# A change to a kernel

A Trainium2 kernel in Tile. Each change is traced through the code before it is run; then its result is given, and at the end why.

## The inputs

From the reference program:

~~~python
D_MODEL = 2048
BATCH = 1
SEQ = 256
DEPTH = 1
HEAD_DIM = 128
N_MIX_HEADS = D_MODEL // HEAD_DIM
A_HEADS = N_MIX_HEADS // 4
B_HEADS = (N_MIX_HEADS - A_HEADS) // 2
C_HEADS = N_MIX_HEADS - A_HEADS - B_HEADS
A_DK = HEAD_DIM
A_DV = HEAD_DIM
A_W = A_HEADS * A_DK
B_W = B_HEADS * HEAD_DIM
C_W = C_HEADS * HEAD_DIM
MIX_W = A_W + B_W + C_W
IN_SPLITS = [A_W, A_W, A_W, A_W, B_W, B_W, B_W, B_HEADS, C_W, C_W, C_W]
IN_COLS = sum(IN_SPLITS)
A_CHUNK = 64
B_Q_BLOCK = 128
C_BLOCK = 256
C_TOPK = 3
C_Q_BLOCK = 64
D_FF = 5632
CONV_W = 3
PLE_DIM = 256
EPS = 1e-6
TINY = 1e-30
NEG = -1e30
MIX_WIDTH = D_MODEL
ATTN_HEAD_DIM = 64
ATTN_WIDTH = MIX_WIDTH // 2
ATTN_HEADS = ATTN_WIDTH // ATTN_HEAD_DIM
DILATION_PATTERNS = ((128, 1), (512, 4), (2048, 16))
QBLK = 128
GLA_WIDTH = MIX_WIDTH - ATTN_WIDTH
GLA_HEADS = 4
GLA_KEY_WIDTH = GLA_WIDTH // 2
GLA_HEAD_DK = GLA_KEY_WIDTH // GLA_HEADS
GLA_HEAD_DV = GLA_WIDTH // GLA_HEADS
GLA_GATE_RANK = 16
GLA_GATE_TAU = 16.0
def setup_inputs(seed=0):
    out = dict(first_inputs(seed))
    for name, value in second_inputs(seed + 1).items():
        if name != "x":
            out[name + "_2"] = value
    return out
def setup_inputs(seed=0):
    import zlib
    import numpy as np
    out = dict(_drawn_inputs(seed))
    spreads = {}
    factors = {'attn_norm': 3.324,
     'fox_bf': 3.708,
     'hgrn_onorm': 7.82,
     'fox_qnorm': 8.0,
     'fox_knorm': 8.0,
     'moba_qnorm': 8.0,
     'moba_knorm': 8.0,
     'ffn_norm': 3.572,
     'conv_b': 8.0,
     'ple_norm': 200.0,
     'attn_norm_w_2': 4.369,
     'rel_bias_table_2': 13.458,
     'gla_gate_b_fwd_2': 6.519,
     'gla_gate_b_bwd_2': 6.834,
     'gla_norm_w_2': 22.958,
     'ffn_norm_w_2': 15.415,
     'final_norm_w_2': 22.344}
    for name, (base, spread) in spreads.items():
        noise = np.random.default_rng([zlib.crc32(name.encode()), seed]).standard_normal(out[name].shape)
        drawn = base * np.exp(spread * noise) if base else spread * noise
        out[name] = __import__('jax').numpy.asarray(drawn.astype(out[name].dtype))
    for name, factor in factors.items():
        out[name] = (out[name] * factor).astype(out[name].dtype)
    return out
~~~

## The kernel

This version passes the check below.

~~~python
import math
from contextlib import ExitStack
from itertools import count
import numpy as np
import concourse.bass as bass
import concourse.tile as tile
from concourse import mybir
from concourse._compat import with_exitstack
F32 = mybir.dt.float32
F32R = mybir.dt.float32r
AF = mybir.ActivationFunctionType
ALU = mybir.AluOpType
AX = mybir.AxisListType
P = 128
T = 256
D = 2048
KT = D // P
NCH = D // 512
FF = 5632
KG = 2
EPS = 1e-6
TINY = 1e-30
NEG = -1e30
W_IN_SIZES = dict(aq=512, af=512, ai=512, ag=512, bq=768, bk=768, bv=768, bf=6, cq=768, ck=768, cv=768)
W_IN_ORDER = ["af", "aq", "ai", "ag", "bf", "bq", "bk", "bv", "cq", "ck", "cv"]
W_IN_WIDTHS = [512, 512, 512, 512, 262, 512, 512, 512, 512, 512, 512, 512, 512, 256]
W_IN2_SIZES = dict(aq=1024, ak=1024, av=1024, gq=512, gk=512, gv=1024, gr=1024, glr=32)
W_IN2_ORDER = ["glr", "gk", "gq", "gv", "gr", "aq", "ak", "av"]
W_IN2_WIDTHS = [288] + [512] * 11 + [256]
W_D = [512] * 4
W_FF = [512] * 11
class Weight:
    def __init__(self, ap, kt, widths):
        self.ap, self.kt, self.widths = ap, kt, widths
        self.base = [0]
        for n in widths:
            self.base.append(self.base[-1] + kt * P * n)
    def block(self, c, g):
        n = self.widths[c]
        sz = P * KG * n
        o = self.base[c] + g * sz
        return self.ap[o : o + sz].rearrange("(p f) -> p f", p=P)
@with_exitstack
def two_blocks_kernel(ctx: ExitStack, tc: tile.TileContext, A: dict, out: bass.AP):
    nc = tc.nc
    sb = ctx.enter_context(tc.tile_pool(name="sb", bufs=1))
    ps = ctx.enter_context(tc.tile_pool(name="ps", bufs=4, space=bass.MemoryType.PSUM))
    dr = ctx.enter_context(tc.tile_pool(name="dr", bufs=1, space=bass.MemoryType.DRAM))
    uid = count()
    def new(shape, tag, bufs, dt=F32):
        return sb.tile(shape, dt, tag=tag, bufs=bufs, name=f"{tag}_{next(uid)}")
    def t4k(dt=F32):
        return new([P, 1024], "t4k", 4, dt)
    def t2k():
        return new([P, 512], "t2k", 8)
    def t1k():
        return new([P, T], "t1k", 6)
    def col(n):
        return new([P, n], f"col{n}", 8)
    def chunk_tile(dt=F32):
        return new([P, 2, 512], "pj", 8, dt)
    def psum(tag="tp"):
        return ps.tile([P, 512], F32, tag=tag, bufs=4, name=f"{tag}_{next(uid)}")
    act, dve, pe, pool = nc.scalar.activation, nc.vector, nc.tensor, nc.gpsimd
    W = {
        "in": Weight(A["w_in"], 16, W_IN_WIDTHS),
        "out": Weight(A["w_out"], 16, W_D),
        "gate": Weight(A["w_gate"], 16, W_FF),
        "up": Weight(A["w_up"], 16, W_FF),
        "down": Weight(A["w_down"], 44, W_D),
        "pgate": Weight(A["w_ple_gate"], 16, W_D),
        "pproj": Weight(A["w_ple_proj"], 2, W_D),
        "in2": Weight(A["w_in_2"], 16, W_IN2_WIDTHS),
        "out2": Weight(A["w_out_2"], 16, W_D),
        "gate2": Weight(A["w_gate_2"], 16, W_FF),
        "up2": Weight(A["w_up_2"], 16, W_FF),
        "down2": Weight(A["w_down_2"], 44, W_D),
    }
    loads, ahead = count(), [False]
    def load_weight(w, c, g):
        deep = ahead[0] and next(loads) % 7 > 2
        raw = new([P, KG * 512], "t4k", 4) if deep else new([P, KG * 512], "raw", 3)
        nc.sync.dma_start(raw[:, : KG * w.widths[c]], w.block(c, g))
        return raw
    ident = new([P, P], "ident", 1)
    nc.sync.dma_start(ident, A["ident"])
    gain0 = new([P, KT], "gain0", 1)
    nc.sync.dma_start(gain0, A["attn_norm"])
    h = [new([P, 2, 512], f"h{c}", 1) for c in range(NCH)]
    xv = A["x"].rearrange("(m p) d -> p m d", p=P)
    early = []
    for o, n in ((0, 256), (256, 256), (512, 512), (1024, 512), (1536, 512)):
        nc.sync.dma_start(h[o // 512][:, :, o % 512 : o % 512 + n], xv[:, :, o : o + n])
        if len(early) < 3:
            early.append(load_weight(W["in"], 0, len(early)))
    cols = new([P, A["cols"].shape[1]], "cols", 1)
    nc.sync.dma_start(cols, A["cols"])
    G_FFN, G_PLE, G_ATTN2, G_FFN2 = (cols[:, 16 * i : 16 * i + 16] for i in range(4))
    CONV = [cols[:, 64 + 44 * i : 108 + 44 * i] for i in range(3)]
    CONVB = cols[:, 196:240]
    FQN, FKN, MQN, MKN = (cols[:, 240 + i : 241 + i] for i in range(4))
    mhalf = new([P, 16], "mhalf", 1)
    dve.memset(mhalf, -0.5)
    def split_weight(w, c, g, tiles=None):
        n = KG * w.widths[c]
        raw = early.pop(0) if early else load_weight(w, c, g)
        hi, lo = tiles or (new([P, KG * 512], "whi", 3, F32R), new([P, KG * 512], "wlo", 3, F32R))
        with tc.high_priority():
            act(hi[:, :n], raw[:, :n], AF.Copy)
            dve.tensor_tensor(lo[:, :n], raw[:, :n], hi[:, :n].bitcast(F32), op=ALU.subtract)
        return hi, lo
    side, tick = [], [0]
    def add_side(gen, after=0):
        side.append([tick[0] + after, gen])
    def pump(width=2):
        tick[0] += 1
        for entry in [e for e in side if e[0] <= tick[0]][:width]:
            wait = next(entry[1], None)
            if wait is None:
                side.remove(entry)
            else:
                entry[0] = tick[0] + wait
    def three_products(o, xhi, xlo, m, wh, wl, first, last):
        tok = slice(m * P, (m + 1) * P)
        pe.matmul(o, xhi[:, tok], wh, start=first, stop=False)
        pe.matmul(o, xhi[:, tok], wl, start=False, stop=False)
        pe.matmul(o, xlo[:, tok], wh, start=False, stop=last)
    def product(w, c, xs, k0=0, order=None, width=2):
        n = w.widths[c]
        acc = [psum("acc"), psum("acc")]
        groups = order if order is not None else list(range(len(xs) // KG))
        for gi, g in enumerate(groups):
            while any(x is None for x in xs[g * KG : g * KG + KG]):
                pump()
            hi, lo = split_weight(w, c, k0 // KG + g)
            for j in range(KG):
                xhi, xlo = xs[g * KG + j]
                first = gi == 0 and j == 0
                last = gi == len(groups) - 1 and j == KG - 1
                wh, wl = hi[:, j * n : (j + 1) * n], lo[:, j * n : (j + 1) * n]
                for m in range(2):
                    three_products(acc[m][:, :n], xhi, xlo, m, wh, wl, first, last)
            pump(width)
        return acc
    def stationary(src, tag, scale=None):
        hi = new([P, T], tag, 32, F32R)
        lo = new([P, T], tag, 32, F32R)
        if scale is None:
            act(hi, src, AF.Copy)
            dve.tensor_tensor(lo, src, hi.bitcast(F32), op=ALU.subtract)
        else:
            act(hi, src, AF.Copy, scale=scale)
            dve.scalar_tensor_tensor(lo, src, scale, hi.bitcast(F32), ALU.mult, ALU.subtract)
        return hi, lo
    def transpose_pair(views, dst=None):
        t = psum() if dst is None else dst
        for m, v in enumerate(views):
            pe.transpose(t[:, m * P : (m + 1) * P], v, ident)
        return t[:, :T]
    def norm_chunk(c, g, st):
        for kk in range(4):
            if kk == 2:
                yield 1
            k = c * 4 + kk
            t = transpose_pair([h[c][:, m, kk * P : (kk + 1) * P] for m in range(2)])
            st.xs[k] = stationary(t, "xT", g[:, k : k + 1])
        for m in range(2):
            junk = t2k()
            act(junk, h[c][:, m], AF.Square, accum_out=st.ssq[:, m, c : c + 1])
        if c == NCH - 1:
            token_r(st)
    class NormState:
        def __init__(self):
            self.ssq = new([P, 2, NCH], "ssq", 2)
            self.xs = [None] * KT
            self.r = new([P, 2], "r2", 2)
    def rsqrt_mean(ss, n, count_):
        ms = new([P, 16], "ms", 4)
        r = new([P, 16], "rs", 8)
        dve.tensor_scalar(ms[:, :n], ss, 1.0 / count_, EPS, ALU.mult, ALU.add)
        pool.tensor_tensor(r[:, :n], ms[:, :n], mhalf[:, :n], op=ALU.pow)
        return r[:, :n]
    def token_r(st):
        ss = new([P, 2], "ss2", 2)
        dve.tensor_reduce(ss, st.ssq, AX.X, ALU.add)
        ms = new([P, 2], "ms2", 2)
        dve.tensor_scalar(ms, ss, 1.0 / D, EPS, ALU.mult, ALU.add)
        pool.tensor_tensor(st.r, ms, mhalf[:, :2], op=ALU.pow)
    def evacuate(acc, r, n=512, func=AF.Copy, dst=None):
        t = chunk_tile() if dst is None else dst
        for m in range(2):
            act(t[:, m, :n], acc[m][:, :n], func, scale=r[:, m : m + 1])
        return t
    def load_const(name, n, tag):
        t = new([P, n], tag, 1, A[name].dtype)
        nc.sync.dma_start(t[:, : A[name].shape[1]], A[name])
        return t
    def load_matrix(name, n, tag):
        src = A[name]
        t = new([P, n], tag, 1, F32R)
        w = src.shape[1]
        for o in range(0, w, 1024):
            e = min(o + 1024, w)
            raw = new([P, KG * 512], "raw", 3)
            nc.sync.dma_start(raw[:, : e - o], src[:, o:e])
            dve.tensor_copy(t[:, o:e], raw[:, : e - o])
        return t
    def load_row(ap, n, tag, bufs):
        t = new([P, n], tag, bufs)
        nc.sync.dma_start(t[:, : ap.shape[0]], ap.partition_broadcast(P))
        return t
    st = NormState()
    for c in range(NCH):
        add_side(norm_chunk(c, gain0, st))
    xs, r = st.xs, st.r
    lbl = new([P, 4], "lbl", 1)
    nc.sync.dma_start(lbl, A["lb_logits"])
    sm = new([P, 4], "sm", 1)
    rc = new([P, 4], "smr", 1)
    dve.tensor_tensor(sm, lbl, lbl, op=ALU.subtract)
    act(sm, sm, AF.Exp)
    dve.reciprocal(rc, sm)
    dve.tensor_tensor(sm, sm, rc, op=ALU.mult)
    dve.tensor_tensor(sm, sm, sm, op=ALU.subtract)
    lb, oml = t2k(), t2k()
    def lower_bounds():
        t = psum()
        for j in range(4):
            pe.matmul(t[:, j * P : (j + 1) * P], sm[:, j : j + 1].broadcast_to([P, P]), ident, start=True, stop=True)
        act(lb, t, AF.Copy)
        act(oml, t, AF.Copy, scale=-1.0, bias=1.0)
        yield 1
    mix = [None] * KT
    w = W["in"]
    v3 = lambda t: t.rearrange("p (m n) -> p m n", m=2)
    bc2 = lambda t: t[:, None, :].broadcast_to([P, 2, 512])
    for _ in range(3):
        pump(1)
    add_side(lower_bounds(), 5)
    acc = product(w, 0, xs, width=1)
    negr = new([P, 2], "negr", 1)
    dve.tensor_scalar(negr, r, -1.0, None, ALU.mult)
    hm = load_matrix("hg_m", 1152, "cm")
    hmask = load_const("hg_mask", 896, "cmask")
    onorm = load_row(A["hgrn_onorm"], P, "onorm", 1)
    umat = hm[:, 1024:1152].bitcast(F32)
    ones = new([P, P], "ones", 1)
    dve.memset(ones, 1.0)
    foxmask = load_const("fox_mask", 384, "foxmask")
    fbf = load_row(A["fox_bf"], 6, "fbf", 1)
    f, s = v3(t4k()), v3(t4k())
    hk = chunk_tile()
    for m in range(2):
        act(f[:, m], acc[m], AF.Sigmoid, scale=r[:, m : m + 1])
        act(hk[:, m], acc[m], AF.Sigmoid, scale=negr[:, m : m + 1])
    dve.tensor_tensor(hk, hk, bc2(oml), op=ALU.mult)
    dve.tensor_tensor(f, f, bc2(oml), op=ALU.mult)
    dve.tensor_tensor(f, f, bc2(lb), op=ALU.add)
    dve.tensor_scalar(f, f, TINY, None, ALU.max)
    dve.tensor_scalar(s, f, 2.0**-60, 2.0**50, ALU.is_lt, ALU.mult)
    dve.scalar_tensor_tensor(f, s, 1.0, f, ALU.max, ALU.mult)
    act(f, f, AF.Ln)
    dve.scalar_tensor_tensor(f, s, -50.0 * math.log(2.0) * 2.0**-50, f, ALU.mult, ALU.add)
    ghi, glo = chunk_tile(F32R), chunk_tile(F32R)
    act(ghi, f, AF.Copy)
    dve.tensor_tensor(glo, f, ghi.bitcast(F32), op=ALU.subtract)
    def hgrn_head(hh):
        hs = slice(hh * P, (hh + 1) * P)
        kx = None
        o_sb = new([P, 2, P], "t1k", 6)
        ss = col(2)
        for m in range(2):
            lv = 1 - m
            xi = 7 * m
            qk = psum()
            pe.transpose(qk[:, 0:P], hq[:, m, hs], ident)
            pe.transpose(qk[:, P : 2 * P], hk[:, m, hs], ident)
            e = t4k().rearrange("p (l t) -> p l t", l=8)
            for half in range(2):
                d = psum()
                cs = slice(m * P + half * 512, m * P + (half + 1) * 512)
                pe.matmul(d, ghi[:, m, hs], hm[:, cs], start=True, stop=False)
                pe.matmul(d, glo[:, m, hs], hm[:, cs], start=False, stop=True)
                act(e[:, half * 4 : half * 4 + 4], d.rearrange("p (l t) -> p l t", l=4), AF.Exp)
            qh = t4k().rearrange("p (l t) -> p l t", l=8)
            qs, ks = (slice(0, 8), slice(0, 7)) if m else (slice(1, 8), slice(0, 8))
            qb = qk[:, None, 0:P].broadcast_to([P, qs.stop - qs.start, P])
            kb = qk[:, None, P : 2 * P].broadcast_to([P, ks.stop - ks.start, P])
            dve.tensor_tensor(qh[:, qs], e[:, qs], qb, op=ALU.mult)
            dve.tensor_tensor(e[:, ks], e[:, ks], kb, op=ALU.mult)
            if m == 0:
                kx = new([P, P], "kx", 4)
                dve.tensor_copy(kx, e[:, 0])
            yield 2
            ap0, ap1 = psum(), psum()
            for l in range(7):
                dst = (ap0 if l < 4 else ap1)[:, (l % 4) * P : (l % 4 + 1) * P]
                pe.matmul(dst, e[:, lv + l], qh[:, lv + l], start=True, stop=True)
            if m == 1:
                pe.matmul(ap1[:, 3 * P : 4 * P], kx, qh[:, xi], start=True, stop=True)
                ax = new([P, P], "kx", 4)
                act(ax, ap1[:, 3 * P : 4 * P], AF.Copy)
            am = t4k()
            dve.tensor_tensor(am[:, :512], ap0, hmask[:, :512], op=ALU.mult)
            dve.tensor_tensor(am[:, 512:896], ap1[:, :384], hmask[:, 512:896], op=ALU.mult)
            at = new([P, P], "at", 4)
            dve.tensor_reduce(at, am[:, :896].rearrange("p (l t) -> p t l", l=7), AX.X, ALU.add)
            junk = new([P, P], "at", 4)
            dg = col(1)
            dve.scalar_tensor_tensor(junk, hq[:, m, hs], 1.0, hk[:, m, hs], ALU.mult, ALU.mult, accum_out=dg)
            yield 2
            ops = psum()
            pe.matmul(ops[:, :P], at, hv[:, m, hs], start=True, stop=m == 0)
            if m == 1:
                pe.matmul(ops[:, :P], ax, hv[:, 0, hs], start=False, stop=True)
            dve.scalar_tensor_tensor(o_sb[:, m], hv[:, m, hs], dg, ops[:, :P], ALU.mult, ALU.add)
            junk = new([P, P], "at", 4)
            act(junk, o_sb[:, m], AF.Square, accum_out=ss[:, m : m + 1])
        ro = rsqrt_mean(ss, 2, P)
        yield 1
        for m in range(2):
            dve.scalar_tensor_tensor(o_sb[:, m], o_sb[:, m], ro[:, m : m + 1], hg[:, m, hs], ALU.mult, ALU.mult)
        yield 2
        mix[hh] = stationary(transpose_pair([o_sb[:, m] for m in range(2)]), "hid")
    hq = evacuate(product(w, 1, xs), r, func=AF.Silu)
    hv = evacuate(product(w, 2, xs), r)
    for hh in range(4):
        add_side(hgrn_head(hh), 6 * hh)
    hg = evacuate(product(w, 3, xs), r, func=AF.Silu)
    for hh in range(4):
        gs = hg[:, :, hh * P : (hh + 1) * P]
        dve.tensor_tensor(gs, gs, onorm[:, None, :].broadcast_to([P, 2, P]), op=ALU.mult)
    def head_norm(t, o, n):
        nh = n // P
        v = t[:, :, o : o + n].rearrange("p m (h d) -> p m h d", d=P)
        sq = t4k()[:, : 2 * n].rearrange("p (m h d) -> p m h d", m=2, d=P)
        dve.tensor_tensor(sq, v, v, op=ALU.mult)
        ss = col(8)
        dve.tensor_reduce(ss[:, : 2 * nh].rearrange("p (m h) -> p m h", m=2), sq, AX.X, ALU.add)
        rr = rsqrt_mean(ss[:, : 2 * nh], 2 * nh, P).rearrange("p (m h) -> p m h", m=2)
        for m in range(2):
            dve.tensor_tensor(v[:, m], v[:, m], rr[:, m, :, None].broadcast_to([P, nh, P]), op=ALU.mult)
    def softmax_rows(lg, parts):
        nm, sm, rc = col(2), col(2), col(2)
        for m, (a, b) in enumerate(parts):
            dve.tensor_reduce(nm[:, m : m + 1], lg[:, a:b], AX.X, ALU.max, negate=True)
            act(lg[:, a:b], lg[:, a:b], AF.Exp, bias=nm[:, m : m + 1], accum_out=sm[:, m : m + 1])
        dve.reciprocal(rc, sm)
        for m, (a, b) in enumerate(parts):
            dve.tensor_scalar(lg[:, a:b], lg[:, a:b], rc[:, m : m + 1], None, ALU.mult)
    def causal_weights(pts, i, qv, kv, gq, gk, make_bias):
        sub, btile = make_bias()
        qT, kT = t1k(), t1k()
        act(qT, transpose_pair(qv), AF.Copy, scale=gq)
        act(kT, transpose_pair(kv), AF.Copy, scale=gk)
        yield 1
        sp = psum()
        pe.matmul(sp[:, 0:P], qT[:, 0:P], kT[:, 0:P], start=True, stop=True)
        pe.matmul(sp[:, P : 3 * P], qT[:, P:T], kT, start=True, stop=True)
        lg = t2k()
        dve.scalar_tensor_tensor(
            lg[:, :384], sp[:, :384], P**-0.5, btile[:, :384], ALU.mult, ALU.subtract if sub else ALU.add
        )
        softmax_rows(lg, ((0, P), (P, 384)))
        yield 2
        pt = psum()
        for j in range(3):
            pe.transpose(pt[:, j * P : (j + 1) * P], lg[:, j * P : (j + 1) * P], ident)
        pts[i] = t2k()
        act(pts[i][:, :384], pt[:, :384], AF.Copy)
    def causal_values(pts, i, vv, idx):
        while pts[i] is None:
            yield 1
        o = psum()
        pe.matmul(o[:, 0:P], vv[0], pts[i][:, 0:P], start=True, stop=True)
        pe.matmul(o[:, P:T], vv[0], pts[i][:, P:T], start=True, stop=False)
        pe.matmul(o[:, P:T], vv[1], pts[i][:, T : 3 * P], start=False, stop=True)
        mix[idx] = stationary(o[:, :T], "hid")
    def tiles_of(t, o):
        return [t[:, m, o : o + P] for m in range(2)]
    c4 = evacuate(product(w, 4, xs), r, 262)
    lf = new([P, 2, 6], "lf", 1)
    dve.tensor_tensor(lf, c4[:, :, 0:6], fbf[:, None, 0:6].broadcast_to([P, 2, 6]), op=ALU.add)
    fa = new([P, 2, 6], "lfa", 1)
    dve.scalar_tensor_tensor(fa, lf, -1.0, lf, ALU.mult, ALU.min)
    act(fa, fa, AF.Exp)
    act(fa, fa, AF.Ln, bias=1.0)
    dve.scalar_tensor_tensor(lf, lf, 0.0, fa, ALU.min, ALU.subtract)
    head_norm(c4, 6, 256)
    fcum = new([P, 2, 6], "fcum", 1)
    def fox_cumsum():
        yield 1
        t = psum()
        pe.matmul(t[:, 0:6], umat, lf[:, 0], start=True, stop=True)
        pe.matmul(t[:, 6:12], ones, lf[:, 0], start=True, stop=False)
        pe.matmul(t[:, 6:12], umat, lf[:, 1], start=False, stop=True)
        dve.tensor_copy(fcum, t[:, 0:12].rearrange("p (m h) -> p m h", m=2))
    add_side(fox_cumsum())
    c5 = evacuate(product(w, 5, xs), r)
    head_norm(c5, 0, 512)
    c6 = evacuate(product(w, 6, xs), r)
    head_norm(c6, 0, 512)
    def fox_bias(hh):
        fb = psum()
        lb0 = lf[:, 0, hh : hh + 1].broadcast_to([P, P])
        lb1 = lf[:, 1, hh : hh + 1].broadcast_to([P, P])
        pe.matmul(fb[:, 0:P], lb0, umat, start=True, stop=True)
        pe.matmul(fb[:, P:T], lb0, ones, start=True, stop=False)
        pe.matmul(fb[:, P:T], lb1, umat, start=False, stop=True)
        bt = t2k()
        for m, (a, b) in enumerate(((0, P), (P, 384))):
            dve.scalar_tensor_tensor(
                bt[:, a:b], fb[:, : b - a], fcum[:, m, hh : hh + 1], foxmask[:, a:b], ALU.subtract, ALU.add
            )
        return True, bt
    def fox_weights(hh):
        q = tiles_of(c4, 6 + hh * P) if hh < 2 else tiles_of(c5, (hh - 2) * P)
        k = tiles_of(c6, hh * P) if hh < 4 else tiles_of(c7, (hh - 4) * P)
        add_side(causal_weights(fw_, hh, q, k, FQN, FKN, lambda: fox_bias(hh)), 4)
    fw_ = [None] * 6
    for hh in range(4):
        fox_weights(hh)
    c7 = evacuate(product(w, 7, xs), r)
    head_norm(c7, 0, 256)
    for hh in range(2):
        add_side(causal_values(fw_, hh, tiles_of(c7, 256 + hh * P), 4 + hh), 1)
    for hh in range(4, 6):
        fox_weights(hh)
    c8 = evacuate(product(w, 8, xs), r)
    for hh in range(2, 6):
        add_side(causal_values(fw_, hh, tiles_of(c8, (hh - 2) * P), 4 + hh), 1)
    def moba_bias(hh):
        bt = new([P, 384], "mbias", 2)
        nc.sync.dma_start(bt, A["moba_bias"][hh])
        return False, bt
    def moba_weights(hh):
        q = tiles_of(c9, hh * P) if hh < 4 else tiles_of(c10, (hh - 4) * P)
        k = tiles_of(c10, 256 + hh * P) if hh < 2 else tiles_of(c11, (hh - 2) * P)
        add_side(causal_weights(mw, hh, q, k, MQN, MKN, lambda: moba_bias(hh)), 4)
    mw = [None] * 6
    c9 = evacuate(product(w, 9, xs), r)
    head_norm(c9, 0, 512)
    c10 = evacuate(product(w, 10, xs), r)
    head_norm(c10, 0, 512)
    for hh in range(2):
        moba_weights(hh)
    c11 = evacuate(product(w, 11, xs), r)
    head_norm(c11, 0, 512)
    for hh in range(2, 6):
        moba_weights(hh)
    c12 = evacuate(product(w, 12, xs), r)
    for hh in range(4):
        add_side(causal_values(mw, hh, tiles_of(c12, hh * P), 10 + hh), 1)
    c13 = evacuate(product(w, 13, xs), r, 256)
    for hh in range(4, 6):
        add_side(causal_values(mw, hh, tiles_of(c13, (hh - 4) * P), 10 + hh), 1)
    def add_to_h(c, acc):
        for m in range(2):
            dve.tensor_tensor(h[c][:, m], h[c][:, m], acc[m], op=ALU.add)
    def residual_norm(w, xin, g, order=None):
        st = NormState()
        for c in range(NCH):
            add_to_h(c, product(w, c, xin, order=order if c == 0 else None))
            add_side(norm_chunk(c, g, st), 1)
        return st.xs, st.r
    ahead[0] = True
    xs, r = residual_norm(W["out"], mix, G_FFN)
    def conv_unit(u, xs, r):
        gt = evacuate(product(W["gate"], u, xs), r)
        ut = evacuate(product(W["up"], u, xs), r)
        def hidden(kk):
            i = u * 4 + kk
            t = psum()
            fs = slice(kk * P, (kk + 1) * P)
            tg = transpose_pair([gt[:, m, fs] for m in range(2)], t)
            tu = transpose_pair([ut[:, m, fs] for m in range(2)], t[:, T:])
            cv = t1k()
            act(cv, tg, AF.Identity, scale=CONV[2][:, i : i + 1], bias=CONVB[:, i : i + 1])
            dve.scalar_tensor_tensor(cv[:, 1:], tg[:, : T - 1], CONV[1][:, i : i + 1], cv[:, 1:], ALU.mult, ALU.add)
            dve.scalar_tensor_tensor(cv[:, 2:], tg[:, : T - 2], CONV[0][:, i : i + 1], cv[:, 2:], ALU.mult, ALU.add)
            act(cv, cv, AF.Gelu_apprx_tanh)
            dve.tensor_tensor(cv, cv, tu, op=ALU.mult)
            return stationary(cv, "hid")
        return hidden
    def swiglu_unit(u, xs, r):
        sg = evacuate(product(W["gate2"], u, xs), r, func=AF.Silu)
        acc = product(W["up2"], u, xs)
        for m in range(2):
            dve.scalar_tensor_tensor(sg[:, m], acc[m], r[:, m : m + 1], sg[:, m], ALU.mult, ALU.mult)
        def hidden(kk):
            return stationary(transpose_pair([sg[:, m, kk * P : (kk + 1) * P] for m in range(2)]), "hid")
        return hidden
    def fill(hid, o, hidden):
        yield 1
        for kk in range(4):
            hid[o + kk] = hidden(kk)
            yield 1
    def ffn(unit, down, xs, r, g):
        groups = [(0, 1), (2, 3), (4, 5), (6, 7), (8, 9), (10,)]
        prev = None
        st = NormState() if g is not None else None
        def drain(u0, hid, last):
            if last and g is None:
                return final_rows(down, u0, hid)
            for c in range(NCH):
                add_to_h(c, product(down, c, hid, k0=u0 * 4))
                if last:
                    add_side(norm_chunk(c, g, st), 1)
        for us in groups:
            hid = [None] * (4 * len(us))
            for i, u in enumerate(us):
                add_side(fill(hid, 4 * i, unit(u, xs, r)))
            if prev is not None:
                drain(*prev, False)
            prev = (us[0], hid)
        drain(*prev, True)
        return (st.xs, st.r) if g is not None else None
    xs, r = ffn(conv_unit, W["down"], xs, r, G_PLE)
    pt = v3(t2k())
    nc.sync.dma_start(pt, A["p"].rearrange("(m p) d -> p m d", p=P))
    px = [None, None]
    def ple_input():
        for k in range(2):
            px[k] = stationary(transpose_pair([pt[:, m, k * P : (k + 1) * P] for m in range(2)]), "hid")
            yield 1
    add_side(ple_input())
    st = NormState()
    for c in range(NCH):
        acc = product(W["pgate"], c, xs)
        sg = chunk_tile()
        for m in range(2):
            act(sg[:, m], acc[m], AF.Sigmoid, scale=r[:, m : m + 1])
        acc = product(W["pproj"], c, px)
        for m in range(2):
            dve.tensor_tensor(sg[:, m], sg[:, m], acc[m], op=ALU.mult)
            dve.tensor_tensor(h[c][:, m], h[c][:, m], sg[:, m], op=ALU.add)
        add_side(norm_chunk(c, G_ATTN2, st), 1)
    xs, r = st.xs, st.r
    tbl = new([33, 16], "tbl", 1)
    dve.memset(tbl, 1.0)
    nc.sync.dma_start(tbl[0:32], A["rel_bias_table_2"])
    oh = new([33, 512], "t2k", 8)
    nc.sync.dma_start(oh, A["mod_onehot"])
    vdr = dr.tile([16, 512], F32, name="vdr")
    def mod_bias_rows():
        yield 1
        vps = psum()
        pe.matmul(vps[0:16], tbl, oh, start=True, stop=True)
        vec = new([16, 512], "t2k", 8)
        act(vec, vps[0:16], AF.Copy)
        nc.sync.dma_start(vdr, vec)
    add_side(mod_bias_rows())
    ahead[0] = False
    mix = [None] * KT
    w = W["in2"]
    gm = load_matrix("gla_m", 1152, "cm")
    gmask = load_const("gla_mask", 896, "cmask")
    gw = new([17, 2, 512], "t4k", 4)
    nc.sync.dma_start(gw, A["gla_w"])
    c0 = evacuate(product(w, 0, xs), r, 288)
    rq = new([P, 2], "rq", 1)
    dve.tensor_scalar(rq, r, P**-0.5, None, ALU.mult)
    la = [None, None]
    def gla_gate(dd):
        lrt = new([17, T], "lrt", 2)
        dve.memset(lrt, 1.0)
        yield 1
        t = psum()
        for m in range(2):
            pe.transpose(t[0:16, m * P : (m + 1) * P], c0[:, m, dd * 16 : dd * 16 + 16], ident)
        dve.tensor_copy(lrt[0:16], t[0:16, :T])
        yield 1
        z, e = v3(t4k()), v3(t4k())
        for m in range(2):
            zp = psum()
            pe.matmul(zp, lrt[:, m * P : (m + 1) * P], gw[:, dd], start=True, stop=True)
            act(z[:, m], zp, AF.Copy)
        dve.scalar_tensor_tensor(e, z, -1.0, z, ALU.mult, ALU.min)
        act(e, e, AF.Exp)
        act(e, e, AF.Ln, bias=1.0)
        dve.scalar_tensor_tensor(z, z, 0.0, e, ALU.min, ALU.subtract)
        ghi, glo = chunk_tile(F32R), chunk_tile(F32R)
        act(ghi, z, AF.Copy)
        dve.tensor_tensor(glo, z, ghi.bitcast(F32), op=ALU.subtract)
        la[dd] = ghi, glo
    for dd in range(2):
        add_side(gla_gate(dd), 2 * dd)
    def split_evacuate(c, lo, hi):
        acc = product(w, c, xs)
        t = chunk_tile()
        for (a, b), (scale, func) in (((0, 256), lo), ((256, 512), hi)):
            for m in range(2):
                act(t[:, m, a:b], acc[m][:, a:b], func, scale=scale[:, m : m + 1])
        return t
    def gla_weights(pts, hh):
        hs = slice(hh * P, (hh + 1) * P)
        kv_ = tiles_of(c0, 32 + hh * P) if hh < 2 else tiles_of(c1, (hh - 2) * P)
        qv_ = tiles_of(c1, 256 + hh * P) if hh < 2 else tiles_of(c2, (hh - 2) * P)
        yield 3
        at = pts[hh] = t2k()
        cross0 = t1k()
        for m in range(2):
            qk = psum()
            pe.transpose(qk[:, 0:P], qv_[m], ident)
            pe.transpose(qk[:, P:T], kv_[m], ident)
            ig, il, ix, ineg = (0, 1, 2, 3) if m else (2, 3, 1, 0)
            ea = t4k().rearrange("p (d l t) -> p d l t", d=2, l=4)
            qa = t4k().rearrange("p (d l t) -> p d l t", d=2, l=4)
            qs, ks = (slice(0, 3), slice(1, 4)) if m else (slice(1, 4), slice(0, 4))
            for dd in range(2):
                d = psum()
                cs = slice(dd * 512 + m * P, dd * 512 + m * P + 384)
                pe.matmul(d[:, :384], la[dd][0][:, m, hs], gm[:, cs], start=True, stop=False)
                pe.matmul(d[:, :384], la[dd][1][:, m, hs], gm[:, cs], start=False, stop=True)
                e, q_ = ea[:, dd], qa[:, dd]
                d3 = d[:, :384].rearrange("p (l t) -> p l t", l=3)
                act(e[:, 1 - m : 4 - m], d3, AF.Exp)
                act(e[:, ineg], d3[:, 1 - m], AF.Exp, scale=-1.0)
                dve.tensor_tensor(q_[:, qs], e[:, qs], qk[:, None, 0:P].broadcast_to([P, 3, P]), op=ALU.mult)
                kb = qk[:, None, P:T].broadcast_to([P, ks.stop - ks.start, P])
                dve.tensor_tensor(e[:, ks], e[:, ks], kb, op=ALU.mult)
            yield 2
            ap_ = psum()
            for dd in range(2):
                b = dd * T
                pe.matmul(ap_[:, b : b + P], ea[:, dd, ineg], qa[:, dd, ig], start=True, stop=True)
                pe.matmul(ap_[:, b + P : b + T], ea[:, dd, il], qa[:, dd, il], start=True, stop=True)
            am = t2k()
            dve.tensor_tensor(am, ap_, gmask[:, :512], op=ALU.mult)
            dve.tensor_reduce(at[:, m * P : (m + 1) * P], am.rearrange("p (l t) -> p t l", l=4), AX.X, ALU.add)
            if m == 0:
                act(cross0[:, 0:P], ea[:, 0, ix], AF.Copy)
                act(cross0[:, P:T], qa[:, 1, ix], AF.Copy)
            else:
                cp = psum()
                pe.matmul(cp[:, 0:P], cross0[:, 0:P], qa[:, 0, ix], start=True, stop=True)
                pe.matmul(cp[:, P:T], ea[:, 1, ix], cross0[:, P:T], start=True, stop=True)
                act(at[:, T:512], cp[:, :T], AF.Copy)
            yield 1
    def gla_values(pts, hh, vt, vo, gt, go):
        while pts[hh] is None:
            yield 1
        at = pts[hh]
        vm = [vt[:, m, vo : vo + T] for m in range(2)]
        ss = col(2)
        os_ = new([P, 2, T], "t2k", 8)
        for m in range(2):
            o = psum()
            pe.matmul(o[:, :T], at[:, m * P : (m + 1) * P], vm[m], start=True, stop=False)
            cross = at[:, T : 3 * P] if m else at[:, 3 * P : 512]
            pe.matmul(o[:, :T], cross, vm[1 - m], start=False, stop=True)
            act(os_[:, m], o[:, :T], AF.Copy)
            junk = t1k()
            act(junk, os_[:, m], AF.Square, accum_out=ss[:, m : m + 1])
        ro = rsqrt_mean(ss, 2, T)
        for m in range(2):
            dve.scalar_tensor_tensor(
                os_[:, m], os_[:, m], ro[:, m : m + 1], gt[:, m, go : go + T], ALU.mult, ALU.mult
            )
        yield 2
        for j in range(2):
            mix[8 + 2 * hh + j] = stationary(
                transpose_pair([os_[:, m, j * P : (j + 1) * P] for m in range(2)]), "hid"
            )
    def gain(t, o, hh):
        g = load_row(A["gla_norm_w_2"][hh * T : (hh + 1) * T], 384, "mbias", 2)
        v = t[:, :, o : o + T]
        dve.tensor_tensor(v, v, g[:, None, :T].broadcast_to([P, 2, T]), op=ALU.mult)
    copy_r, copy_rq, silu_r = (r, AF.Copy), (rq, AF.Copy), (r, AF.Silu)
    c1 = split_evacuate(1, copy_r, copy_rq)
    gw_ = [None] * 4
    add_side(gla_weights(gw_, 0))
    add_side(gla_weights(gw_, 1))
    c2 = split_evacuate(2, copy_rq, copy_r)
    add_side(gla_weights(gw_, 2))
    add_side(gla_weights(gw_, 3))
    c3 = split_evacuate(3, copy_r, copy_r)
    c4 = split_evacuate(4, copy_r, silu_r)
    gain(c4, 256, 0)
    add_side(gla_values(gw_, 0, c2, 256, c4, 256), 1)
    c5 = split_evacuate(5, silu_r, silu_r)
    gain(c5, 0, 1)
    gain(c5, 256, 2)
    add_side(gla_values(gw_, 1, c3, 0, c5, 0), 1)
    add_side(gla_values(gw_, 2, c3, 256, c5, 256), 1)
    c6 = split_evacuate(6, silu_r, copy_r)
    gain(c6, 0, 3)
    add_side(gla_values(gw_, 3, c4, 0, c6, 0), 1)
    def mod_at(hp, which):
        o = which * 1024 + hp * P + 256
        return mc[o // 512], o % 512
    def mod_weights(all_pts, hp):
        (qc, qo), (kc, ko) = mod_at(hp, 0), mod_at(hp, 1)
        qT, kT = t1k(), t1k()
        act(qT, transpose_pair(tiles_of(qc, qo)), AF.Copy)
        act(kT, transpose_pair(tiles_of(kc, ko)), AF.Copy)
        yield 1
        pts = all_pts[hp] = chunk_tile()
        sps = [psum(), psum()]
        for m in range(2):
            for a in range(2):
                rows = slice(a * 64, a * 64 + 64)
                pe.matmul(
                    sps[a][:, m * T : (m + 1) * T], qT[rows, m * P : (m + 1) * P], kT[rows], start=True, stop=True
                )
        lgs = []
        for a in range(2):
            hh = hp * 2 + a
            bt = new([P, 384], "mbias", 2)
            row = vdr[hh : hh + 1, :]
            nc.sync.dma_start(bt, bass.AP(row.tensor, row.offset, [[1, P], [1, 384]]))
            lg = t2k()
            for m in range(2):
                ms = slice(m * T, (m + 1) * T)
                dve.scalar_tensor_tensor(
                    lg[:, ms], sps[a][:, ms], 0.125, bt[:, m * P : m * P + T][:, ::-1], ALU.mult, ALU.add
                )
            softmax_rows(lg, ((0, T), (T, 512)))
            lgs.append(lg)
        yield 2
        for a in range(2):
            pt = psum()
            for kb in range(2):
                for m in range(2):
                    pe.transpose(
                        pt[:, kb * T + m * P : kb * T + (m + 1) * P],
                        lgs[a][:, m * T + kb * P : m * T + (kb + 1) * P],
                        ident,
                    )
            act(pts[:, a], pt, AF.Copy)
    def mod_values(all_pts, hp):
        while all_pts[hp] is None:
            yield 1
        pts = all_pts[hp]
        vc, vo = mod_at(hp, 2)
        o = psum()
        for kb in range(2):
            for a in range(2):
                pe.matmul(
                    o[a * 64 : a * 64 + 64, :T],
                    vc[:, kb, vo + a * 64 : vo + a * 64 + 64],
                    pts[:, a, kb * T : (kb + 1) * T],
                    start=kb == 0,
                    stop=kb == 1,
                )
        mix[hp] = stationary(o[:, :T], "hid")
    mc = [c6]
    for c in (7, 8):
        mc.append(split_evacuate(c, copy_r, copy_r))
    pw = [None] * 8
    for hp in range(2):
        add_side(mod_weights(pw, hp))
    mc.append(split_evacuate(9, copy_r, copy_r))
    for hp in range(2, 6):
        add_side(mod_weights(pw, hp))
    mc.append(split_evacuate(10, copy_r, copy_r))
    for hp in range(2):
        add_side(mod_values(pw, hp), 1)
    for hp in range(6, 8):
        add_side(mod_weights(pw, hp))
    mc.append(split_evacuate(11, copy_r, copy_r))
    for hp in range(2, 6):
        add_side(mod_values(pw, hp), 1)
    mc.append(evacuate(product(w, 12, xs), r, 256))
    for hp in range(6, 8):
        add_side(mod_values(pw, hp), 1)
    ahead[0] = True
    xs, r = residual_norm(W["out2"], mix, G_FFN2, order=[4, 5, 6, 7, 0, 1, 2, 3])
    def final_rows(down, u0, hid):
        ahead[0] = False
        ov = out.rearrange("(m p) d -> m p d", p=P)
        tags = [("pj", 8)] * 8 + [("t4k", 4)] * 4 + [("whi", 3)] * 2 + [("wlo", 3)] * 2
        store = [new([P, KG * 512], t, n, F32R) for t, n in tags]
        blocks, gains = {}, []
        while any(x is None for x in hid):
            pump()
        for m in range(2):
            ss = new([P, NCH], "ssf", 2)
            for c in range(NCH):
                acc = psum("acc")
                if m == 0:
                    fw = new([P, 512], "t2k", 8)
                    nc.sync.dma_start(fw, A["final_norm_w_2"][c * 512 : (c + 1) * 512].partition_broadcast(P))
                    gains.append(fw)
                for g in range(2):
                    if m == 0:
                        blocks[c, g] = split_weight(down, c, u0 * 2 + g, (store[2 * c + g], store[8 + 2 * c + g]))
                    hi, lo = blocks[c, g]
                    for j in range(KG):
                        wh, wl = hi[:, j * 512 : (j + 1) * 512], lo[:, j * 512 : (j + 1) * 512]
                        three_products(acc, *hid[g * KG + j], m, wh, wl, g + j == 0, g + j == 2)
                hm_ = h[c][:, m]
                dve.tensor_tensor(hm_, hm_, acc, op=ALU.add)
                act(t2k(), hm_, AF.Square, accum_out=ss[:, c : c + 1])
                if c < NCH - 1:
                    dve.tensor_tensor(hm_, hm_, gains[c], op=ALU.mult)
            s1 = col(1)
            dve.tensor_reduce(s1, ss, AX.X, ALU.add)
            rr = rsqrt_mean(s1, 1, D)
            for c in range(NCH):
                hm_ = h[c][:, m]
                if c == 0:
                    act(hm_, hm_, AF.Copy, scale=rr)
                elif c < NCH - 1:
                    dve.tensor_scalar(hm_, hm_, rr, None, ALU.mult)
                else:
                    dve.scalar_tensor_tensor(hm_, hm_, rr, gains[c], ALU.mult, ALU.mult)
                nc.sync.dma_start(ov[m, :, c * 512 : (c + 1) * 512], hm_)
    ffn(swiglu_unit, W["down2"], xs, r, None)
def _pack(w, widths, parts=None):
    if parts is not None:
        w = np.concatenate([w[:, a:b] for a, b in parts], axis=1)
    k = w.shape[0]
    out, o = [], 0
    for n in widths:
        b = w[:, o : o + n].reshape(k // (P * KG), KG, P, n).transpose(0, 2, 1, 3)
        out.append(np.ascontiguousarray(b).reshape(-1))
        o += n
    return np.concatenate(out)
def _column_parts(sizes, order):
    off, o = {}, 0
    for name, n in sizes.items():
        off[name] = (o, o + n)
        o += n
    return [off[name] for name in order]
def _constants():
    f = np.float32
    j = np.arange(P)[:, None]
    t = np.arange(P)[None, :]
    c = {"ident": np.eye(P, dtype=f)}
    lev, masks = [], []
    for half in (64, 32, 16, 8, 4, 2, 1):
        mid = (t // (2 * half)) * 2 * half + half
        lev.append(np.where(t >= mid, (j >= mid) & (j <= t), (j > t) & (j < mid)))
        smid = (j // (2 * half)) * 2 * half + half
        masks.append((smid == mid) & (j < mid) & (t >= mid))
    c["hg_m"] = np.concatenate([j > t] + lev + [j <= t], axis=1).astype(f)
    c["hg_mask"] = np.concatenate(masks, axis=1).astype(np.float16)
    cz = np.zeros((P, P), bool)
    c["fox_mask"] = np.where(np.concatenate([j < t, cz, j < t], axis=1), f(-NEG), f(0)).astype(f)
    slopes = np.exp2(-8.0 * np.arange(1, 7, dtype=f) / f(6)).astype(f)
    q = np.concatenate([np.broadcast_to(j, (P, P)), np.broadcast_to(j + P, (P, T))], axis=1)
    k = np.concatenate([t[0], t[0], t[0] + P])[None, :]
    dist = (q - k).astype(f)
    c["moba_bias"] = np.stack([np.where(dist >= 0, -s * dist, f(NEG)) for s in slopes]).astype(f)
    same = (j // 64) == (t // 64)
    lo_t, lo_j = t < 64, j < 64
    fg = same & (j <= t)
    fl = np.where(lo_t, lo_j & (j > t), ~lo_j & (j <= t))
    bg = same & (j >= t)
    bl = np.where(lo_t, lo_j & (j >= t), ~lo_j & (j < t))
    gm = [j > t, fg, fl, j <= t, j >= t, bg, bl, j < t]
    c["gla_m"] = (np.concatenate(gm, axis=1) / 16.0).astype(f)
    c["gla_mask"] = np.concatenate([fg, lo_j & ~lo_t, bg, ~lo_j & lo_t], axis=1).astype(np.float16)
    rel = 255 - np.arange(512)
    n = np.abs(rel)
    large = 8 + (np.log(np.maximum(n, 1) / 8) / math.log(1024 / 8) * 8).astype(np.int64)
    bucket = np.where(rel > 0, 16, 0) + np.where(n < 8, n, np.minimum(large, 15))
    mult = (n <= 64).astype(int) + (rel % 4 == 0) + (rel % 16 == 0)
    oh = np.zeros((33, 512), f)
    oh[bucket, np.arange(512)] = 1.0
    oh[32] = np.where(mult > 0, np.log(np.maximum(mult, 1)), NEG)
    c["mod_onehot"] = oh
    return c
def _device_arrays(inputs):
    a = {n: np.asarray(v) for n, v in inputs.items()}
    cols = [a[n].reshape(-1, P).T for n in ("ffn_norm", "ple_norm", "attn_norm_w_2", "ffn_norm_w_2")]
    cols += [a["conv_w"][0, i].reshape(-1, P).T for i in range(3)]
    cols += [a[n].reshape(-1, P).T for n in ("conv_b", "fox_qnorm", "fox_knorm", "moba_qnorm", "moba_knorm")]
    d = {
        "x": a["x"][0],
        "p": a["p"][0, 0],
        "attn_norm": a["attn_norm"].reshape(-1, P).T,
        "cols": np.concatenate(cols, axis=1),
        "w_in": _pack(a["w_in"][0], W_IN_WIDTHS, _column_parts(W_IN_SIZES, W_IN_ORDER)),
        "w_in_2": _pack(a["w_in_2"][0], W_IN2_WIDTHS, _column_parts(W_IN2_SIZES, W_IN2_ORDER)),
        "gla_w": np.stack(
            [
                np.concatenate([a["gla_gate_w_" + s][0], a["gla_gate_b_" + s]], axis=0)
                for s in ("fwd_2", "bwd_2")
            ],
            axis=1,
        ),
        "rel_bias_table_2": a["rel_bias_table_2"],
    }
    for n in ("w_out", "w_down", "w_ple_gate", "w_ple_proj", "w_out_2", "w_down_2"):
        d[n] = _pack(a[n][0], W_D)
    for n in ("w_gate", "w_up", "w_gate_2", "w_up_2"):
        d[n] = _pack(a[n][0], W_FF)
    d["lb_logits"] = a["lb_logits"].reshape(-1, P).T
    for n in ("hgrn_onorm", "fox_bf", "gla_norm_w_2", "final_norm_w_2"):
        d[n] = a[n].reshape(-1)
    d.update(_constants())
    return {n: np.ascontiguousarray(v) for n, v in d.items()}
def kernel(**inputs):
    import concourse.bacc as bacc
    from concourse.bass_utils import run_bass_kernel_spmd
    nc = bacc.Bacc("TRN2", target_bir_lowering=False, num_devices=1)
    arrays = {f"in_{n}": v for n, v in _device_arrays(inputs).items()}
    aps = {
        n[3:]: nc.dram_tensor(n, v.shape, mybir.dt.from_np(v.dtype), kind="ExternalInput").ap()
        for n, v in arrays.items()
    }
    out = nc.dram_tensor("out", (T, D), F32, kind="ExternalOutput").ap()
    with tile.TileContext(nc) as tc:
        two_blocks_kernel(tc, aps, out)
    res = run_bass_kernel_spmd(nc, [arrays], core_ids=[0])
    return res.results[0]["out"].reshape(1, T, D)
~~~

## The check

Each version is built for the chip and then run in the instruction-level simulator with its race detector on. The run must end, and the outputs must be finite and agree with the reference within bounds. A version can fail by a data race, a semaphore race, a deadlock, NaN or inf, wrong values, a read of memory that it has not written, or a refusal by the build. The simulator fills memory that was never written with NaN and refuses most reads of bytes that still belong to an earlier tile. Tile gives a tile its slot at its first write; tiles of one tag take their slots in the order in which the code first writes them, while other ready work may be reordered; a deadlock over slots is found when the kernel is built.

## Change 1, to the kernel above

~~~diff
--- before.py
+++ after.py
@@ -40,6 +40,38 @@
         sz = P * KG * n
         o = self.base[c] + g * sz
         return self.ap[o : o + sz].rearrange("(p f) -> p f", p=P)
+class OrderedTensorE:
+    def __init__(self, tc):
+        self.tc, self.nc, self.last = tc, tc.nc, None
+    def _queue(self, made):
+        ins = made.ins
+        if self.last is not None:
+            self.tc.add_manual_dep(
+                ins,
+                self.last.name,
+                mybir.DependencyInfo(mybir.DependencyClass.NoSync, mybir.DependencyReason.DATA),
+                reason="order",
+            )
+        self.last = ins
+        return made
+    def matmul(self, *args, **kw):
+        return self._queue(self.nc.tensor.matmul(*args, **kw))
+    def transpose(self, *args, **kw):
+        return self._queue(self.nc.tensor.transpose(*args, **kw))
+    def again(self, out, rhs, start, stop):
+        pe, held = self.nc.tensor, self.last
+        made = mybir.InstMatmult(
+            name=self.nc.get_next_instruction_name(),
+            engine=held.engine,
+            start_tensor_calc=start,
+            stop_tensor_calc=stop,
+            tile_size=held.tile_size,
+            tile_position=held.tile_position,
+            ldweights=False,
+            ins=[pe.lower_ap(rhs), held.ins[1]],
+            outs=[pe.lower_ap(out)],
+        )
+        return self._queue(pe.add_instruction(made))
 @with_exitstack
 def two_blocks_kernel(ctx: ExitStack, tc: tile.TileContext, A: dict, out: bass.AP):
     nc = tc.nc
@@ -61,7 +93,7 @@
         return new([P, 2, 512], "pj", 8, dt)
     def psum(tag="tp"):
         return ps.tile([P, 512], F32, tag=tag, bufs=4, name=f"{tag}_{next(uid)}")
-    act, dve, pe, pool = nc.scalar.activation, nc.vector, nc.tensor, nc.gpsimd
+    act, dve, pe, pool = nc.scalar.activation, nc.vector, OrderedTensorE(tc), nc.gpsimd
     W = {
         "in": Weight(A["w_in"], 16, W_IN_WIDTHS),
         "out": Weight(A["w_out"], 16, W_D),
@@ -123,7 +155,7 @@
     def three_products(o, xhi, xlo, m, wh, wl, first, last):
         tok = slice(m * P, (m + 1) * P)
         pe.matmul(o, xhi[:, tok], wh, start=first, stop=False)
-        pe.matmul(o, xhi[:, tok], wl, start=False, stop=False)
+        pe.again(o, wl, False, False)
         pe.matmul(o, xlo[:, tok], wh, start=False, stop=last)
     def product(w, c, xs, k0=0, order=None, width=2):
         n = w.widths[c]
~~~

### Trace

1. The diff, hunk by hunk.
- Hunk 1 adds `OrderedTensorE`. `_queue` adds a `NoSync` manual edge between each new TensorE instruction and `self.last`. `matmul` and `transpose` wrap the builders. `again` builds a `mybir.InstMatmult` with `ldweights=False`, `ins=[pe.lower_ap(rhs), held.ins[1]]`, and tile size and position copied from `held`.
- Hunk 2 binds `pe` to `OrderedTensorE(tc)`, so every matmul and transpose in the kernel joins one chain. No pool, tag, shape or `bufs` changes.
- Hunk 3 replaces the middle matmul of `three_products` with `pe.again(o, wl, False, False)`. It writes the `acc` PSUM tile, reads `wlo` (in `final_rows` a `store` tile) and reads the stationary `xhi[:, tok]` from tag `xT` or `hid`.

2. Does the edge point the right way? The call is `add_manual_dep(ins, self.last.name, ...)`, with the new instruction first and the older one's name second. The builder's `issue_after(ins)` is described as adding an edge to `ins` from each instruction queued behind it, so "from" is the later instruction and "to" the earlier. The call matches that: the new instruction follows `last`. All uses of `pe` in the body are `pe.matmul`, `pe.transpose` or `pe.again`, so no attribute is missing. On the first call `self.last is None`, and that call is the `pe.transpose` in `norm_chunk`, reached by `pump(1)`. `again` never sees `None`.

3. Which instruction is `held`? In `three_products` the line before `again` is `pe.matmul(o, xhi[:, tok], wh, start=first, stop=False)`, with no `yield` or `pump` between. So `held` is always that matmul.
- First trip, `product(w, 0, xs)`, g=0, j=0, m=0: matmul into `acc[0][:, :512]`, stationary `xhi[:, 0:128]`, moving `hi[:, 0:512]`, start true. Then `again` with moving `lo[:, 0:512]`. Then `xlo[:, 0:128]` with `hi[:, 0:512]`.
- Middle trip, c=4, n=262, j=1, m=1: `wl = lo[:, 262:524]`, output `acc[1][:, :262]`, stationary `xhi[:, 128:256]`.
- Last trip, `final_rows`, m=1, c=3, g=1, j=1: `wl = lo[:, 512:1024]` of `store[15]`.

In each, the stationary is 128 by 128 at partition 0, the same for both instructions, so the copied tile size and position fit.

4. Do the array's weights survive until `again`? The Trainium skill, "TensorE: Matmul & The Clock Gate", states that matmuls start and finish in program order and that only a weight load is pulled ahead, into a non-conflicting row group or the background buffer. The danger is another TensorE instruction scheduled between `held` and `again`, for example a transpose from a side generator. The chain forbids it: every TensorE instruction has an edge to its predecessor in source order, so the queue order is the source order. `again` may stall for `dve.tensor_tensor(lo...)` while the queue stands behind it, which leaves the weights in place.

5. Is the operand list right and legal? `again` still names the stationary as `held.ins[1]`, and `wl` is float32r in SBUF, output fp32 in one PSUM bank, as in the replaced line. The lines that lay out `ins` for `matmul`, that return `made.ins`, and that accept `ldweights=False` for float32r are not printed. The builder's notes say a float32r matmul loads its own weights, so `held` is the loader itself and `held.ins[1]` is the only link to that operand. The list is built as moving first, stationary second, with the second taken from the same index of `held`, which is self-consistent. The Trainium skill does not say whether a float32r matmul may skip its load. This stays an open risk, not a finding.

6. Are the accumulation flags unchanged? `start=False, stop=False` become `start_tensor_calc` and `stop_tensor_calc`. The Trainium skill, "PSUM — Partial Sum Buffer", states that a matmul without the first flag adds where the written-bit is set. `held` has just written the same columns `[:, :n]` on all four quadrants, so `again` adds. The chain also fixes interleaved groups such as `mod_values` (kb0 a0, kb0 a1, kb1 a0, kb1 a1) to source order, where a=0 and a=1 occupy partitions 0–63 and 64–127. In `final_rows`, `g + j == 0` holds only at (0,0) and `g + j == 2` only at (1,1), so the flags agree with four k-tiles.

7. Are the reads of `again` tracked? It enters through `pe.add_instruction(made)` with lowered patterns for `wl`, `xhi` and `o`, and Tile records dependencies per instruction from tile accesses. The `wlo` tile is written by `split_weight` before the `j` loop, so the writer precedes the read. After the change `again` is the only reader of `lo`; it names `lo` in `ins`, which gives both the wait on VectorE and the release of the slot. The `xhi` slot is held by the same list. No semaphore is written by hand.

8. Can the chain deadlock over slots? Slots are given in source order per tag, and TensorE is now in source order too. A cycle needs a tile whose first write waits for a slot whose holder has a reader later in the source, where that reader depends on something chained behind.
- `acc`, 4 slots: `product` takes two and they are read before the next but one `product`. `swiglu_unit` and the `pgate`/`pproj` pair hold at most four.
- `tp`, 4 slots: no PSUM tile is read across a `yield`. In `hgrn_head`, `qk` and two `d` are consumed before `yield 2`; then `ap0`, `ap1`; at m=0 `ops` runs on into m=1's `qk`, `d`, `d`, each earlier tile already read. `causal_weights` takes `fb` and two pairs; `mod_weights` takes two `sps`.
- `whi`/`wlo`, 3 slots: read within their own group.

These three close in source order.

9. Tags held across yields.
- `t4k`, 4 slots: `hgrn_head` holds `e` and `qh` over `yield 2`, and `am` is the third. Heads start 6 ticks apart and take their m=1 pair 4 ticks in, released 2 ticks later. Head 0 starts near tick T, holds at T..T+2 and T+4..T+6; head 1 takes two at T+6, after head 0's step in list order has read its pair. `head_norm` adds one `sq`: peak 4.
- `gla_weights`: two generators side by side, `pump` width 2, each holding `ea`, `qa` over `yield 2`: four slots, with `gw`, `z`, `e` read earlier in source. `ahead[0] = False` keeps weight loads off `t4k` here. Four generators can overlap: heads 0 and 1 start at c2 tick 1, take m=0 tiles at tick 4, read at 6, take m=1 at 7, read at c3 tick 1. Heads 2 and 3 start at c3 tick 2 at the latest and take tiles three ticks later. The count stays at 4.
- `hid`, 32 slots: `mix` needs 32; `pts` producers precede. In `ffn` two groups of 16 tiles fit, and the previous group is drained in source before the third fills. Correction: the third group's `fill` runs during its second unit, before `drain(prev)`, but `prev` is then group two only, as group one drained a trip earlier; group two's 16 plus group three's 16 is 32.
- `pj`, 8 slots, and `t2k`, 8 slots: writers are ScalarE evacuations; during FoX the live chunks are `hk`, `ghi`, `glo`, `hq`, `hv`, `hg`, `c4`, `c5`, and the heads end about 26 ticks after c2, before `c6` needs a ninth.

No cycle appears.

10. Weighing. No certain fault was found. The riskiest new access is `again` relying on weights left in the array, closed by `add_manual_dep(ins, self.last.name, ...)` together with `held.ins[1]` in `ins`. Remaining risks are a refusal of the hand-built instruction and a slot cycle in a tightly counted tag. The forecast is a pass.

Verdict before the run: it passes the check (chance of passing: 66 in 100).

### Result

The version deadlocked.

~~~text
DeadlockException: Deadlock detected!
Tile mbias_2595_11923 (needed by I-11924, InstDMACopy from kernel.py::242) is waiting for a slot of tag 'mbias' of pool 'sb' (bufs=2); all of that tag's slots are held by mbias_2552_11732, mbias_2594_11920.
Tile xT_2176_10037 (needed by I-10039, InstActivation from kernel.py::184) is waiting for a slot of tag 'xT' of pool 'sb' (bufs=32); all of that tag's slots are held by xT_2053_9593, xT_2054_9594, xT_2056_9600, xT_2057_9601, xT_2062_9625, xT_2063_9626, xT_2065_9632, xT_2066_9633, xT_2075_9665, xT_2076_9666, xT_2078_9672, xT_2079_9673, xT_2084_9697, xT_2085_9698, xT_2087_9704, xT_2088_9705, xT_2097_9737, xT_2098_9738, xT_2100_9744, xT_2101_9745, xT_2106_9769, xT_2107_9770, xT_2109_9776, xT_2110_9777, xT_2122_9813, xT_2123_9814, xT_2125_9820, xT_2126_9821, xT_2134_9852, xT_2135_9853, xT_2137_985 [cut]
Tile t4k_2284_10494 (needed by I-10495, InstDMACopy from kernel.py::115) is waiting for a slot of tag 't4k' of pool 'sb' (bufs=4); all of that tag's slots are held by t4k_2244_10325, t4k_2247_10343, t4k_2250_10361, t4k_2253_10379.
Tile tp_2221_10239 (needed by I-10240, InstMatmult from kernel.py::60) is waiting for a slot of tag 'tp' of pool 'ps' (bufs=4); all of that tag's slots are held by tp_2175_10034, tp_2178_10041, tp_2184_10066, tp_2187_10073.
Tile whi_2245_10327 (needed by I-10329, InstActivation from kernel.py::141) is waiting for a slot of tag 'whi' of pool 'sb' (bufs=3); all of that tag's slots are held by whi_2228_10255, whi_2239_10291, whi_2242_10309.
Tile raw_2296_10566 (needed by I-10567, InstDMACopy from kernel.py::115) is waiting for a slot of tag 'raw' of pool 'sb' (bufs=3); all of that tag's slots are held by raw_2259_10402, raw_2264_10426, raw_2273_10458.
If the tiles on a line above must be live at the same time, raise bufs= for their tag or give some of them another tag.
  line 937, in kernel: with tile.TileContext(nc) as tc:
~~~

## Why change 1 failed

Another version passed the same check. Against the failing version (the hunks that bear on the fault; 5 others are left out):

~~~diff
--- before.py
+++ after.py
@@ -40,38 +40,6 @@
         sz = P * KG * n
         o = self.base[c] + g * sz
         return self.ap[o : o + sz].rearrange("(p f) -> p f", p=P)
-class OrderedTensorE:
-    def __init__(self, tc):
-        self.tc, self.nc, self.last = tc, tc.nc, None
-    def _queue(self, made):
-        ins = made.ins
-        if self.last is not None:
-            self.tc.add_manual_dep(
-                ins,
-                self.last.name,
-                mybir.DependencyInfo(mybir.DependencyClass.NoSync, mybir.DependencyReason.DATA),
-                reason="order",
-            )
-        self.last = ins
-        return made
-    def matmul(self, *args, **kw):
-        return self._queue(self.nc.tensor.matmul(*args, **kw))
-    def transpose(self, *args, **kw):
-        return self._queue(self.nc.tensor.transpose(*args, **kw))
-    def again(self, out, rhs, start, stop):
-        pe, held = self.nc.tensor, self.last
-        made = mybir.InstMatmult(
-            name=self.nc.get_next_instruction_name(),
-            engine=held.engine,
-            start_tensor_calc=start,
-            stop_tensor_calc=stop,
-            tile_size=held.tile_size,
-            tile_position=held.tile_position,
-            ldweights=False,
-            ins=[pe.lower_ap(rhs), held.ins[1]],
-            outs=[pe.lower_ap(out)],
-        )
-        return self._queue(pe.add_instruction(made))
 @with_exitstack
 def two_blocks_kernel(ctx: ExitStack, tc: tile.TileContext, A: dict, out: bass.AP):
     nc = tc.nc
@@ -93,7 +61,7 @@
         return new([P, 2, 512], "pj", 8, dt)
     def psum(tag="tp"):
         return ps.tile([P, 512], F32, tag=tag, bufs=4, name=f"{tag}_{next(uid)}")
-    act, dve, pe, pool = nc.scalar.activation, nc.vector, OrderedTensorE(tc), nc.gpsimd
+    act, dve, pe, pool = nc.scalar.activation, nc.vector, nc.tensor, nc.gpsimd
     W = {
         "in": Weight(A["w_in"], 16, W_IN_WIDTHS),
         "out": Weight(A["w_out"], 16, W_D),
@@ -155,7 +124,7 @@
     def three_products(o, xhi, xlo, m, wh, wl, first, last):
         tok = slice(m * P, (m + 1) * P)
         pe.matmul(o, xhi[:, tok], wh, start=first, stop=False)
-        pe.again(o, wl, False, False)
+        pe.matmul(o, xhi[:, tok], wl, start=False, stop=False)
         pe.matmul(o, xlo[:, tok], wh, start=False, stop=last)
     def product(w, c, xs, k0=0, order=None, width=2):
         n = w.widths[c]
~~~

The cycle forms in the `pgate` loop. Its `xs` fill all 32 `xT` slots (16 hi/lo pairs), and every `product(W["pgate"], c, xs)` up to c=3 reads them. `add_side(norm_chunk(c, G_ATTN2, st), 1)` for c=0 is pumped during c=1. Its four transpose pairs take all four `tp` slots (`tp_2175`, `tp_2178`, `tp_2184`, `tp_2187`), and their readers need new `xT` tiles: `xT_2176` (I-10039) waits. `tp_2221` (I-10240) then waits for `tp`. Counting tile numbers places it at the first transpose of chunk 1, after group 0 of c=2; likely, as the message names no loop. `_queue` chains the remaining `pgate` matmuls behind it, and only those free `xT`. The `whi`, `t4k`, `raw` and `mbias` lines are likely pile-up.

The rule comes from the message and the check's terms: a tile waits while its tag's slots are all held, and other ready work may be reordered. That reordering protected this loop in the passing kernel: the `pgate` matmuls write `acc`, not `tp`, and overtake the blocked transpose.

The repair drops `OrderedTensorE`, rebinds `pe` to `nc.tensor` and restores the matmul in place of `pe.again`. That cures the cycle and gives up the weight reuse. The wait is circular.

On a chip. The build stops while the instructions are being ordered, so no program exists and nothing reaches a chip.

The trace in hindsight. Step 8 stated the right condition for a cycle, but steps 8 and 9 never counted `xT`. Step 8 closed `tp` with "no PSUM tile is read across a `yield`" and "These three close in source order", assuming that a reader placed next in source can run. The reader in `stationary` first needs a slot: `new([P, T], tag, 32, F32R)` twice for each of 16 k-tiles leaves none spare. In `residual_norm` and `ffn` the old `xs` are finished in source before `norm_chunk`; in the `pgate` loop three more products read them. "No cycle appears" in step 9 is therefore false.

Step 9's "about 26 ticks" is low: head 3 starts at tick 18, reads `hg` at 27 and ends at 29 at the earliest, still before the evacuation of `c6` at 32. Four smaller slips did no harm. Step 8's "read within their own group" is false in `final_rows`, where `store` keeps two `whi` and two `wlo` tiles until the m=1 pass. In step 9, head 0 first runs at tick 1, takes its m=1 pair at 5 and reads it at 7, so head 1 takes its two at 6 while that pair is still held; the peak is still 4. Heads 2 and 3 of `gla_weights` start at c3 tick 3, not "tick 2 at the latest", because heads 0 and 1 fill the pump width at ticks 1 and 2. "Writers are ScalarE evacuations" is too narrow, since VectorE writes `glo` in `pj` and `lg` in `t2k`. The open risk of step 5, float32r with `ldweights=False`, is not run; the passing version lacks it.

To carry over. When a change forces one engine into source order, check every pool tag, exactly full ones first, for a tile first written in source before the last reader of the slots' holders. Follow a blocked write back to the tiles it reads, since their slots stay held too.
